# A change to a kernel

A Trainium2 kernel in raw Bass. Each change is traced through the code before it is run; then its result is given, and at the end why.

## The inputs

From the reference program:

~~~python
D_MODEL = 1024
BATCH = 1
SEQ = 512
DEPTH = 1
HEAD_DIM = 64
A_HEADS = 4
IDX_HEADS = 8
IDX_DIM = 32
DSA_TOPK_MAX = 256
B_HEADS = 4
B_KV_HEADS = 2
WINDOW = 128
C_HEADS = 4
MOBA_BLOCK = 256
MOBA_TOPK = 3
MOBA_Q_CHUNK = 64
D_HEADS = 4
Q_BLOCK = 128
N_BRANCH = 4
BRANCH_WIDTH = 4 * HEAD_DIM
PEER_HEADS = 8
N_KEYS = 128
N_EXPERTS = N_KEYS * N_KEYS
PEER_QDIM = 128
PEER_TOPK = 16
PEER_CHUNK = 128
LN_EPS = 1e-5
NEG_INF = -1e30
DEEPNORM_ALPHA = (2 * DEPTH) ** 0.25
DEEPNORM_BETA = (8 * DEPTH) ** -0.25
IN_WIDTHS = (
    A_HEADS * HEAD_DIM, HEAD_DIM, HEAD_DIM,
    IDX_HEADS * IDX_DIM, IDX_DIM, IDX_HEADS,
    B_HEADS * HEAD_DIM, B_KV_HEADS * HEAD_DIM, B_KV_HEADS * HEAD_DIM,
    C_HEADS * HEAD_DIM, C_HEADS * HEAD_DIM, C_HEADS * HEAD_DIM,
    D_HEADS * HEAD_DIM, D_HEADS * HEAD_DIM, D_HEADS * HEAD_DIM,
    N_BRANCH * D_MODEL,
)
IN_COLS = sum(IN_WIDTHS)
V_COLUMN_GROUPS = (2, 8, 11, 14)
kernel_name = 'hybrid_dsa_swa_moba_stickbreak_peer'
def setup_inputs(seed: int = 0) -> dict:
    key = jax.random.key(seed)
    ks = jax.random.split(key, 13)
    nrm = lambda k, shape: jax.random.normal(k, shape, jnp.float32)
    x = nrm(ks[0], (BATCH, SEQ, D_MODEL))
    bounds = np.concatenate([[0], np.cumsum(IN_WIDTHS)])
    col_scale = np.ones((IN_COLS,), np.float32)
    for gi in V_COLUMN_GROUPS:
        col_scale[bounds[gi]:bounds[gi + 1]] = DEEPNORM_BETA
    w_in = nrm(ks[1], (DEPTH, D_MODEL, IN_COLS)) * (D_MODEL ** -0.5) * jnp.asarray(col_scale)
    w_branch = nrm(ks[2], (DEPTH, N_BRANCH, BRANCH_WIDTH, D_MODEL)) * (BRANCH_WIDTH ** -0.5 * DEEPNORM_BETA)
    w_out = nrm(ks[3], (DEPTH, D_MODEL, D_MODEL)) * (D_MODEL ** -0.5 * DEEPNORM_BETA)
    attn_sinks = 0.5 * nrm(ks[4], (DEPTH, B_HEADS))
    ln1_g = 1.0 + 0.02 * nrm(ks[5], (DEPTH, D_MODEL))
    ln1_b = 0.02 * nrm(ks[6], (DEPTH, D_MODEL))
    peer_wq = nrm(ks[7], (DEPTH, D_MODEL, PEER_HEADS * PEER_QDIM)) * (D_MODEL ** -0.5)
    peer_subkeys = nrm(ks[8], (DEPTH, PEER_HEADS, 2, N_KEYS, PEER_QDIM // 2)) * ((PEER_QDIM // 2) ** -0.5)
    peer_u = nrm(ks[9], (DEPTH, N_EXPERTS, D_MODEL)) * (D_MODEL ** -0.5 * DEEPNORM_BETA)
    peer_v = nrm(ks[10], (DEPTH, N_EXPERTS, D_MODEL)) * ((PEER_HEADS * PEER_TOPK) ** -0.5 * DEEPNORM_BETA)
    ln2_g = 1.0 + 0.02 * nrm(ks[11], (DEPTH, D_MODEL))
    ln2_b = 0.02 * nrm(ks[12], (DEPTH, D_MODEL))
    return {'x': x, 'w_in': w_in, 'w_branch': w_branch, 'w_out': w_out, 'attn_sinks': attn_sinks,
            'ln1_g': ln1_g, 'ln1_b': ln1_b, 'peer_wq': peer_wq, 'peer_subkeys': peer_subkeys,
            'peer_u': peer_u, 'peer_v': peer_v, 'ln2_g': ln2_g, 'ln2_b': ln2_b}
def setup_inputs(seed=0):
    import zlib
    import numpy as np
    out = dict(_drawn_inputs(seed))
    spreads = {}
    factors = {'attn_sinks': 8.0,
     'ln1_g': 2.697,
     'ln1_b': 2.731,
     'peer_wq': 4.89,
     'peer_subkeys': 4.872,
     'peer_u': 5.183,
     'peer_v': 4.875,
     'ln2_g': 2.827,
     'ln2_b': 2.887}
    for name, (base, spread) in spreads.items():
        noise = np.random.default_rng([zlib.crc32(name.encode()), seed]).standard_normal(out[name].shape)
        drawn = base * np.exp(spread * noise) if base else spread * noise
        out[name] = jnp.asarray(drawn.astype(out[name].dtype))
    for name, factor in factors.items():
        out[name] = (out[name] * factor).astype(out[name].dtype)
    return out
~~~

## The kernel

This version passes the check below. Parts that the changes do not touch are left out, as marked.

~~~python
import concourse.bass as bass
from concourse import mybir
F32 = mybir.dt.float32
F32R = mybir.dt.float32r
U32 = mybir.dt.uint32
ALU = mybir.AluOpType
ACT = mybir.ActivationFunctionType
P = 128
S = 512
NT = S // P
DM = 1024
KC = DM // P
# ... lines 13 to 19 left out
NK = 128
# ... lines 21 to 31 left out
U_OUT = N_ATT + N_MERGE
U_WQ = U_OUT + KC
U_EXP = U_WQ + KC
U_VAL = U_EXP + P
U_END = U_VAL + P
RAW = 4
# ... lines 38 to 41 left out
DT = S - P
# ... lines 43 to 50 left out
GATE_GROUP, GELU_GROUP = 16, 4
# ... lines 52 to 58 left out
    b, at = divmod(k - FIRST_UNITS, ROUTE_UNITS + MARK_UNITS)
# ... lines 60 to 77 left out
V_UNITS = {2: (9, 0), 7: (4, 1), 8: (5, 2), 13: (10, 3), 14: (11, 4), 20: (4, 5)}
# ... lines 79 to 90 left out
def filled_by(s):
    return 4 if s < -1 else KC + (KC * N_FILL - KC) * (s + 1) // N_ITEM
def units_in(s):
    return range(N_FIRST + (filled_by(s - 1) if s >= 0 else 0) // KC, N_FIRST + filled_by(s) // KC)
# ... lines 95 to 102 left out
def col_at(kt):
    return S * kt - P * kt * (kt - 1) // 2
def peer_block(nc, xT, x_rows, w_units, u_units, v_rows, u_rows, sinks, ln1_g, ln1_b, subk, ln2_g, ln2_b,
               gelu_d, gate_d, out):
    base = 16512
    def at(name, kb, shape, dt=F32):
        return nc.alloc_sbuf_tensor_at(name, shape, dt, offset=base + int(kb * 1024))
    raw = at("raw", 0, [P, RAW, DM])
    w_hi = at("w_hi", 16, [P, RAW, DM], F32R)
    w_lo = at("w_lo", 32, [P, RAW, DM], F32R)
    tok_hi = at("tok_hi", 48, [P, KC, S], F32R)
    tok_lo = at("tok_lo", 64, [P, KC, S], F32R)
    R = 80
    projT = at("projT", R + 0, [P, 12, S])
    v_tok = at("v_tok", R + 24, [P, 6, NT, P])
    gates = at("gates", R + 36, [P, 16, S])
    y = at("y", R + 68, [P, 8, S])
    x_raw = at("x_raw", R + 68, [P, KC, S])
    row = [at(f"row{i}", R + 84 + 4 * i, [P, 2, S]) for i in range(2)]
    ls = [at(f"ls{i}", R + 92 + 4 * i, [P, 2, S]) for i in range(2)]
    bias = ls[0]
    colw = [at(f"colw{i}", R + 100 + 4 * i, [P, 2, S]) for i in range(2)]
    tmp = at("tmp", R + 108, [P, 2, S])
    dist = at("dist", R + 113, [P, S])
    dist_w = at("dist_w", R + 115, [P, 2 * P])
    dist_a = at("dist_a", R + 116, [P, 1280])
    ident = at("ident", R + 121, [P, P])
    neg_after = at("neg_after", R + 121.5, [P, P])
    neg_ones = at("neg_ones", R + 122, [P, P])
    seen = at("seen", R + 122.5, [P, P])
    hide = at("hide", R + 123, [P, P])
    unseen = at("unseen", R + 123.5, [P, P])
    iota = at("iota", R + 124, [P, P])
    small = at("small", R + 124.5, [P, 160])
    mx, nbias, rsum, esink, rinv = (small[:, 8 * i:8 * i + 8].rearrange("p (a t) -> p a t", a=2) for i in range(5))
    top8 = small[:, 40:48]
    sink_t = small[:, 48:52]
    sink8 = small[:, 52:56]
    stats = small[:, 56:104].rearrange("p (t a s) -> p t a s", t=4, a=2)
    mean_var = small[:, 104:112].rearrange("p (t s) -> p t s", t=4)
    var_eps = small[:, 112:116]
# ... lines 144 to 151 stand in the diff
    y_lo = [at(f"y_lo{g}", R + kb, [P, S], F32R) for g, kb in enumerate((12, 14, 18, 20, 22, 26, 28, 30))]
    x_tok = at("x_tok", R + 68, [P, NT, DM])
    m_hi = at("m_hi", R + 84, [P, KC, S], F32R)
    m_lo = at("m_lo", R + 100, [P, KC, S], F32R)
    prod = [at("prod0", R + 24, [P, S]), at("prod1", R + 16, [P, S]),
            at("prod2", R + 116, [P, S]), at("prod3", R + 118, [P, S])]
    ln_g = at("ln_g", R + 0, [P, DM])
    ln_b = at("ln_b", R + 4, [P, DM])
    sk_raw = at("sk_raw", R + 8, [P, EH, 2 * NK])
    sk_hi = at("sk_hi", R + 16, [P, EH, 2 * NK], F32R)
    sk_lo = at("sk_lo", R + 24, [P, EH, 2 * NK], F32R)
    q_hi = at("q_hi", R + 84, [P, EH, S], F32R)
    q_lo = at("q_lo", R + 100, [P, EH, S], F32R)
    sub = at("sub", R + 36, [P, NT, 2 * EH * NK])
    cand = at("cand", R + 0, [P, EH, 10, 8])
    s_top = at("s_top", R + 8, [P, EH, 2, EK])
    i_top = at("i_top", R + 9, [P, EH, 2, EK], U32)
    c_top = at("c_top", R + 10, [P, EH, EK])
    c_pos = at("c_pos", R + 10.5, [P, EH, EK], U32)
    c_row = at("c_row", R + 11, [P, EH * EK])
    c_col = at("c_col", R + 11.5, [P, EH * EK])
    c_line, c_low, c_eight = (at(f"c_part{i}", R + 4 + 0.5 * i, [P, EH * EK], U32) for i in range(3))
    c_last, c_second, c_other = (at(f"c_part{i}", R + 4 + 0.5 * i, [P, EH * EK]) for i in range(3, 6))
    pick = at("pick", R + 12, [P, 3, P])
    g_T = at("g_T", R + 14.5, [P, P])
    g_sum = at("g_sum", R + 15.5, [P, 2, EH])
    match = at("match", R + 0, [P, 4, 4, P])
    left = at("left", R + 16, [P, 4, 4, P])
    right = at("right", R + 24, [P, 4, 4, P])
    gelu_t = at("gelu_t", R + 32, [P, 2, DT])
    stage = [at(f"stage{i}", R + 84 + 16 * i, [P, P, TOK]) for i in range(2)]
    eid = at("eid", R + 121.5, [P, P], U32)
# ... lines 184 to 196 left out
    ps = nc.alloc_psum_tensor("ps", [P, 8, S], F32)
# ... lines 198 to 207 left out
    item_scores, item_read, t_full, t_read_act, t_read_dve, vt_full, vt_read = (sem(n) for n in (
        "item_scores", "item_read", "t_full", "t_read_act", "t_read_dve", "vt_full", "vt_read"))
    nbias_set, exp_done, sink_exp, probs_set = (sem(n) for n in ("nbias_set", "exp_done", "sink_exp", "probs_set"))
    abs_set, stick_exp, stick_ln, softplus_set, keep_hi_set, keep_lo_set, signs_set, weight_exp = (sem(n) for n in (
        "abs_set", "stick_exp", "stick_ln", "softplus_set", "keep_hi_set", "keep_lo_set", "signs_set", "weight_exp"))
# ... lines 213 to 251 left out
    with nc.Block() as block:
# ... lines 253 to 330 left out
        def _(pool):
# ... lines 332 to 417 left out
            for t in range(NT - 1):
                times_g(t, ln2_gt, norm2_set, scaled2_set)
                pool.wait_ge(scaled2_set, t + 1)
                pool.tensor_tensor(x_tok[:, t, :], x_tok[:, t, :], ln2_bt[:], ALU.add).then_inc(out_set, 1)
        @block.scalar
        def _(act):
            def split_hi(n):
# ... lines 425 to 427 left out
                act.activation(w_hi[:, n % RAW, :], raw[:, n % RAW, :], ACT.Copy).then_inc(hi_done, 1)
            def projected(n):
                kind, k = UNITS[n]
                act.wait_ge(unit_done, n + 1)
                act.activation(projT[:, k, :] if kind == "proj" else gates[:, k, :], ps[:, n % 2, :], ACT.Copy)\
                    .then_inc(bank_read, 1)
            def v_to_tokens(n):
                act.wait_ge(vt_full, V_ORDER.index(n) + 1)
                act.activation(v_tok[:, V_UNITS[n][1]], ps[:, n % 2, :].rearrange("p (t c) -> p t c", t=NT),
                               ACT.Copy).then_inc(vt_read, 1)
            def relu_scores(first):
                for s in range(first, first + 4):
                    act.wait_ge(score_full, s + 1)
                    if s >= 2:
                        act.wait_ge(idx_added, s - 1)
                    n = (s // IH + 2) * P
                    act.activation(tmp[:, s % 2, :n], index_bank(s)[:, :n], ACT.Relu, scale=IDX_SCALE)\
                        .then_inc(relu_done, 1)
            def exponents(s):
                kind, i, n = kind_of(s), s % 4, keys_of(kind_of(s), s % 4)[1]
                if kind != "D":
                    act.wait_ge(nbias_set, soft_item(s) + 1)
                    for ab in range(2):
                        act.activation(row[s % 2][:, ab, :n], row[s % 2][:, ab, :n], ACT.Exp, scale=SCALE,
                                       bias=nbias[:, ab, i:i + 1], accum_out=rsum[:, ab, i:i + 1]).then_inc(exp_done, 1)
                    if kind == "B":
                        for ab in range(2):
                            h = HEADS[2 * (s // 4) + ab][1]
                            act.activation(esink[:, ab, i:i + 1], sink_t[:, h:h + 1], ACT.Exp,
                                           bias=nbias[:, ab, i:i + 1]).then_inc(sink_exp, 1)
                else:
                    if s - 8 >= 2:
                        act.wait_ge(t_read_dve, s - 8 - 1)
                    act.wait_ge(item_scores, 2 * (s + 1))
                    act.activation(ls[s % 2][:, :, :n], ps[:, 2:4, :n], ACT.Abs).then_inc(abs_set, 1)
                    act.wait_ge(abs_set, s - 8 + 1)
                    act.activation(ls[s % 2][:, :, :n], ls[s % 2][:, :, :n], ACT.Exp, scale=-SCALE).then_inc(stick_exp, 1)
# ... lines 465 to 473 stand in the diff
                    act.wait_ge(t_full, s + 1)
                    if s >= 2:
                        act.wait_ge(pv_done, 2 * (s - 1))
                    act.activation(colw[s % 2][:, :, :n], ps[:, 4:6, :n], ACT.Copy).then_inc(t_read_act, 1)
                else:
                    act.wait_ge(t_read_dve, s - 8 + 1)
                    act.activation(colw[s % 2][:, :, :n], colw[s % 2][:, :, :n], ACT.Exp).then_inc(weight_exp, 1)
            def unit(n):
                if n + HI_AHEAD < U_END:
                    split_hi(n + HI_AHEAD)
                projected(n)
            act.preload_act_table_set("natural_log_exp_and_others")
            split_hi(0)
            for c in range(0, KC, 2):
                act.wait_ge(x_in[c // 2], 16)
                act.activation(tok_hi[:, c:c + 2, :], x_raw[:, c:c + 2, :], ACT.Copy).then_inc(x_hi, 1)
            for n in range(1, HI_AHEAD):
                split_hi(n)
            act.wait_ge(const_in, 16)
            for n in range(N_FIRST):
                unit(n)
                if n == N_IDX - 1:
                    act.wait_ge(bank_read, N_IDX)
                    for r in range(0, P, ID):
                        act.dma_start(projT[r:r + ID, 8, :], projT[HD:HD + ID, 9, :]).then_inc(kidx_in, 16)
                if n == N_IDX:
                    v_to_tokens(2)
                if n >= N_IDX:
                    relu_scores(4 * (n - N_IDX))
            v_to_tokens(7)
            v_to_tokens(8)
            act.wait_ge(consts, 1)
            act.activation(after_r[:], neg_after[:], ACT.Copy).then_inc(signs_set, 1)
            act.activation(ones_r[:], neg_ones[:], ACT.Copy).then_inc(signs_set, 1)
# ... lines 508 to 519 stand in the diff
                    act.wait_ge(y_set, p + 1)
                    act.activation(y_hi[pair_slot(p)][:], y[:, pair_slot(p), :], ACT.Copy).then_inc(y_hi_set, 1)
            act.activation(gates[:, 0:4, :], gates[:, 0:4, :], ACT.Sigmoid).then_inc(sig_kept, 1)
            act.wait_ge(pv_done, 2 * N_ITEM)
            act.activation(y_hi[pair_slot(7)][:], ps[:, 7, :], ACT.Copy).then_inc(y_hi_set, 1)
            late = 0
            for k, (kind, c) in enumerate(MERGE):
                n = N_ATT + k
                if k > 0:
                    split_hi(n + HI_AHEAD)
                if kind == "gate":
                    act.wait_ge(unit_done, n + 1)
                    act.wait_ge(merge_step, 4 * (c // 4 - NH) + 1)
                    act.activation(gates[:, c - 16, :], ps[:, late % 2, :], ACT.Sigmoid).then_inc(bank_read, 1)
                    late += 1
                elif c + 1 < NH:
                    act.activation(gates[:, 4 * c + 4:4 * c + 8, :], gates[:, 4 * c + 4:4 * c + 8, :], ACT.Sigmoid)\
                        .then_inc(sig_kept, 1)
            for n in range(U_OUT, U_WQ - HI_AHEAD):
                split_hi(n + HI_AHEAD)
            act.wait_ge(sk_in, 32)
            act.wait_ge(m_set, KC)
            act.activation(sk_hi[:], sk_raw[:], ACT.Copy).then_inc(sk_hi_set, 1)
            def root(t, var_sem, std_sem):
                act.wait_ge(var_sem, t + 1)
                act.activation(stdev[:, t:t + 1], var_eps[:, t:t + 1], ACT.Sqrt).then_inc(std_sem, 1)
            def hT_high(t):
                act.wait_ge(hT_full, t + 1)
                act.activation(tok_hi[:, :, t * P:(t + 1) * P],
                               ps[:, 2 * t:2 * t + 2, :].rearrange("p a (c q) -> p (a c) q", c=4), ACT.Copy)\
                    .then_inc(hT_hi, 1)
            root(0, var_set, std_set)
            root(1, var_set, std_set)
# ... lines 553 to 562 left out
            for h in range(EH):
# ... lines 564 to 567 left out
                act.activation(q_hi[:, h, :], ps[:, h, :], ACT.Copy).then_inc(q_hi_set, 1)
            for f in range(16):
                act.wait_ge(sub_full, f + 1)
                act.activation(sub[:, f // 4, S * (f % 4):S * (f % 4) + S], ps[:, 2 + f % 4, :], ACT.Copy)\
                    .then_inc(sub_set, 1)
            def gelu_of(j):
                act.wait_ge(unit_done, U_EXP + j + 1)
                kept = j - (P - KEPT)
                if kept >= 0:
                    to = gelu_in[kept // GELU_GROUP][:, kept % GELU_GROUP, :]
                    act.activation(to, ps[:, j % 2, 0:DT], ACT.Gelu).then_inc(bank_read, 1)
# ... lines 579 to 587 left out
            def scale_match(q):
# ... lines 589 to 591 left out
                for t in range(4):
                    tok = slice(4 * quad + t, 4 * quad + t + 1)
                    ins = act.activation(right[:, s, t, :], match[:, s, t, :], ACT.Copy, scale=g_T[:, tok])
                ins.then_inc(right_act, 1)
            def take_gates(q):
# ... lines 597 to 600 left out
                act.activation(stage[body % 2][:, :, 4 * quad:4 * quad + 4],
                               ps[:, 2 + q % 3, :].rearrange("p (t j) -> p j t", t=4), ACT.Copy).then_inc(gate_read, 1)
# ... lines 603 to 638 left out
            def gh_high(j):
# ... lines 640 to 642 left out
                act.activation(gh_hi[:, j % 4, :], gh[:, j % 2, :], ACT.Copy).then_inc(gh_hi_set, 1)
# ... lines 644 to 662 left out
        def _(dve):
# ... lines 664 to 677 left out
            for s in range(3 * IH):
# ... lines 679 to 685 left out
                else:
                    ins = dve.scalar_tensor_tensor(acc, tmp[:, s % 2, :n], w, acc, ALU.mult, ALU.add)
                ins.then_inc(idx_added, 1)
                dve.wait_ge(idx_added, s + 1)
                if h == IH - 1:
                    link(dve.tensor_tensor(dist_a[:, o + n - P:o + n], dist_a[:, o + n - P:o + n], unseen[:], ALU.add))
            def choose_keys(r):
# ... lines 693 to 697 left out
                if r % (TOPK // 8) == TOPK // 8 - 1:
                    link(dve.tensor_scalar(left_over, left_over, 0.5 * (TAKEN + UNSEEN), BIG, ALU.is_gt, ALU.mult))
                    link(dve.tensor_tensor(left_over, left_over, dist[:, S - n:S], ALU.add))
            def scores(s):
                kind, i, p = kind_of(s), s % 4, s // 4
                n = keys_of(kind, i)[1]
                if kind != "D":
                    if i == 0 or kind == "A":
# ... lines 706 to 708 left out
                        for ab in range(2):
                            slope = SLOPE[kind][HEADS[2 * p + ab][1]]
                            ins = dve.tensor_scalar(bias[:, ab, :src.shape[1]], src, -slope / SCALE, None, ALU.mult)
                        link(ins)
                    width = {"A": n, "B": 2 * P, "C": S}[kind]
                    if s >= 2:
                        dve.wait_ge(t_full, s - 1)
                    dve.wait_ge(item_scores, 2 * (s + 1))
                    for ab in range(2):
                        ins = dve.tensor_tensor_reduce(
                            out=row[s % 2][:, ab, :n], in0=ps[:, 2 + ab, :n], in1=bias[:, ab, width - n:width], scale=1.0,
                            scalar=-3.0e38, op0=ALU.add, op1=ALU.max, accum_out=mx[:, ab, i:i + 1])
                    ins.then_inc(item_read, 1)
                    dve.wait_ge(item_read, s + 1)
                    if kind == "B":
                        for ab in range(2):
                            h = HEADS[2 * p + ab][1]
                            ins = dve.tensor_scalar(nbias[:, ab, i:i + 1], mx[:, ab, i:i + 1], sink8[:, h:h + 1], -SCALE,
                                                    ALU.max, ALU.mult)
                    else:
                        ins = dve.tensor_scalar(nbias[:, :, i], mx[:, :, i], -SCALE, None, ALU.mult)
                    ins.then_inc(nbias_set, 1)
                else:
                    dve.wait_ge(abs_set, s - 8 + 1)
                    dve.tensor_scalar(tmp[:, :, :n], ps[:, 2:4, :n], SCALE, None, ALU.mult).then_inc(item_read, 1)
                    dve.wait_ge(item_read, s + 1)
            def scores_end(s):
                kind, i = kind_of(s), s % 4
                n = keys_of(kind, i)[1]
                if kind != "D":
                    dve.wait_ge(exp_done, 2 * (soft_item(s) + 1))
                    if kind == "B":
                        dve.wait_ge(sink_exp, 2 * (s - 16 + 1))
                        link(dve.tensor_tensor(rsum[:, :, i], rsum[:, :, i], esink[:, :, i], ALU.add))
                    link(dve.reciprocal(rinv[:, :, i], rsum[:, :, i]))
                    for ab in range(2):
                        dve.tensor_scalar(row[s % 2][:, ab, :n], row[s % 2][:, ab, :n], rinv[:, ab, i:i + 1],
                                          None, ALU.mult).then_inc(probs_set, 1)
                else:
                    last = slice(i * P, (i + 1) * P)
                    softplus, logs = row[s % 2], ls[s % 2]
                    dve.wait_ge(t_full, s - 1)
                    dve.wait_ge(stick_ln, s - 8 + 1)
                    link(dve.scalar_tensor_tensor(softplus[:, :, :n], tmp[:, :, :n], 0.0, logs[:, :, :n],
                                                  ALU.max, ALU.add))
                    dve.tensor_tensor(softplus[:, :, last], softplus[:, :, last],
                                      seen[:].unsqueeze(1).to_broadcast([P, 2, P]), ALU.mult).then_inc(softplus_set, 1)
# ... lines 756 to 762 stand in the diff
            def weights(s):
                if kind_of(s) != "D":
                    return
# ... lines 766 to 772 stand in the diff
                dve.tensor_copy(y[:, pair_slot(p), :], ps[:, 6 + p % 2, :]).then_inc(y_set, 1)
            def y_low(p, y_):
                dve.wait_ge(y_hi_set, p + 1)
                dve.tensor_tensor(y_lo[pair_slot(p)][:], y_, y_hi[pair_slot(p)][:].bitcast(F32), ALU.subtract)\
                    .then_inc(y_lo_set, 1)
            r = 0
# ... lines 779 to 786 stand in the diff
                    for _ in range(CHOICES[s] if s < len(CHOICES) else 0):
                        choose_keys(r)
# ... lines 789 to 794 stand in the diff
            for c in range(KC):
                for k, n in enumerate((2, 3, 1, 0)):
                    if k < 3:
                        dve.wait_ge(branch_full, 3 * c + k + 1)
                    else:
                        dve.wait_ge(unit_done, N_ATT + MERGE.index(("branch", c)) + 1)
                    if c < NH:
                        dve.wait_ge(sig_kept, c + 1)
                    else:
                        dve.wait_ge(bank_read, N_ATT + 4 * (c - NH) + n + 1)
                    slot = (4 * c + n) % 16
                    dve.tensor_tensor(prod[n][:], branch_bank(c, n), gates[:, slot, :], ALU.mult).then_inc(prod_set, 1)
                dve.wait_ge(prod_set, 4 * c + 4)
                dve.tensor_tensor(prod[0][:], prod[0][:], prod[1][:], ALU.add).then_inc(merge_step, 1)
                dve.wait_ge(merge_step, 4 * c + 1)
                dve.tensor_tensor(prod[2][:], prod[2][:], prod[3][:], ALU.add).then_inc(merge_step, 1)
                dve.wait_ge(merge_step, 4 * c + 2)
                dve.tensor_tensor(prod[0][:], prod[0][:], prod[2][:], ALU.add).then_inc(merge_step, 1)
                dve.wait_ge(merge_step, 4 * c + 3)
                dve.tensor_copy(m_hi[:, c, :], prod[0][:]).then_inc(merge_step, 1)
                dve.wait_ge(merge_step, 4 * c + 4)
                dve.tensor_tensor(m_lo[:, c, :], prod[0][:], m_hi[:, c, :].bitcast(F32), ALU.subtract).then_inc(m_set, 1)
                dve.wait_ge(m_set, c + 1)
            def norm(t, add, var_sem, std_sem, done, meanwhile=lambda: None, on_act=False):
                z, one = x_tok[:, t, :], slice(t, t + 1)
                add(t)
                dve.bn_stats(stats[:, t, 0], x_tok[:, t, 0:S])
                link(dve.bn_stats(stats[:, t, 1], x_tok[:, t, S:DM]))
                link(dve.bn_aggr(mean_var[:, t], stats[:, t]))
                dve.tensor_scalar(var_eps[:, one], mean_var[:, t, 1:2], EPS, None, ALU.add).then_inc(var_sem, 1)
                meanwhile()
                dve.wait_ge(std_sem, t + 1)
                link(dve.reciprocal(rstd[:, one], stdev[:, one]))
                link(dve.tensor_scalar(newton[:, one], var_eps[:, one], rstd[:, one], rstd[:, one], ALU.mult, ALU.mult))
                link(dve.tensor_scalar(newton[:, one], newton[:, one], -0.5, 1.5, ALU.mult, ALU.add))
# ... lines 830 to 837 left out
            def plus_b(t, b_tile, scaled, done):
                dve.wait_ge(scaled, t + 1)
                dve.tensor_tensor(x_tok[:, t, :], x_tok[:, t, :], b_tile[:], ALU.add).then_inc(done, 1)
            def last_tile(g_tile, b_tile, done):
                link(dve.tensor_tensor(x_tok[:, NT - 1, :], x_tok[:, NT - 1, :], g_tile[:], ALU.mult))
                dve.tensor_tensor(x_tok[:, NT - 1, :], x_tok[:, NT - 1, :], b_tile[:], ALU.add).then_inc(done, 1)
# ... lines 844 to 848 left out
            def add_sum(t):
                z = x_tok[:, t, :]
                link(dve.scalar_tensor_tensor(
                    z.rearrange("p (a n) -> p a n", a=2), z.rearrange("p (a n) -> p a n", a=2), ALPHA,
                    ps[:, 2 * t:2 * t + 2, :], ALU.mult, ALU.add))
# ... lines 854 to 884 left out
            def dot(e):
                dve.wait_ge(u_in[e % U_SLOTS], 16 * (e // U_SLOTS + 1))
                dve.tensor_tensor_reduce(
                    out=u_got[e % U_SLOTS][:], in0=u_got[e % U_SLOTS][:], in1=ps[:, 6:8, :].rearrange("p a n -> p (a n)"), scale=1.0, scalar=0.0,
                    op0=ALU.mult, op1=ALU.add, accum_out=h_own[:, e:e + 1]).then_inc(dot_done, 1)
            def fma(e):
# ... lines 891 to 894 left out
                else:
                    dve.wait_ge(fma_done, e - 1)
                    dve.scalar_tensor_tensor(own[e % 2][:], v_got[e % V_SLOTS][:], w_own[:, e:e + 1], own[e % 2][:],
                                             ALU.mult, ALU.add).then_inc(fma_done, 1)
            def route(b, dots_here=lambda: None):
# ... lines 900 to 920 left out
                dve.tensor_tensor(cand[:, :, 0:2, :].rearrange("p h a c -> p h (a c)"),
                                  s1[:, :, 0:1].to_broadcast([P, EH, EK]), s2, ALU.add)
                dve.tensor_tensor(cand[:, :, 2:9, :], s1[:, :, 1:8].unsqueeze(3).to_broadcast([P, EH, 7, 8]),
                                  s2[:, :, 0:8].unsqueeze(2).to_broadcast([P, EH, 7, 8]), ALU.add)
                settled(dve.tensor_tensor(cand[:, :, 9, :], s1[:, :, 8:16], s2[:, :, 0:1].to_broadcast([P, EH, 8]),
                                          ALU.add))
# ... lines 927 to 952 left out
                dve.scalar_tensor_tensor(c_row[:], c_line[:], -1.0, c_last[:], ALU.add, ALU.max)
# ... lines 954 to 959 left out
                for p, rank in ((0, c_row), (1, c_col)):
# ... lines 961 to 966 left out
                    settled(dve.tensor_reduce(pick[:, p, :], hot, mybir.AxisListType.X, ALU.add))
                    dots_here()
                if b == 0:
                    dve.scalar_tensor_tensor(eid[:], pick[:, 0, :], float(NK), pick[:, 1, :], ALU.mult, ALU.add)\
# ... lines 971 to 973 left out
                settled(dve.tensor_reduce(g_sum[:, 0, :], g, mybir.AxisListType.X, ALU.add))
                settled(dve.reciprocal(g_sum[:, 1, :], g_sum[:, 0, :]))
                to = g_own if b == 0 else pick[:, 2, :]
                dve.tensor_tensor(to[:].rearrange("p (h k) -> p h k", h=EH), g,
# ... lines 978 to 1014 left out
            def add_ffn(t):
                if t == 0:
                    z = x_tok[:, 0, :]
                    dve.wait_ge(fma_done, P)
                    link(dve.scalar_tensor_tensor(z, z, ALPHA, own[0][:], ALU.mult, ALU.add))
                    link(dve.tensor_tensor(z, z, own[1][:], ALU.add))
# ... lines 1021 to 1080 left out
        def _(pe):
# ... lines 1082 to 1085 left out
            def project(n, bank):
                wait_lo(pe, n)
                s = n % RAW
                tokens = slice(P, S) if n >= U_EXP else slice(0, S)
                to = ps[:, bank, 0:DT] if n >= U_EXP else ps[:, bank, :]
                for c in range(KC):
                    cols = slice(c * P, (c + 1) * P)
                    last = three(to, w_hi[:, s, cols], w_lo[:, s, cols], tok_hi[:, c, tokens], tok_lo[:, c, tokens],
                                 c == 0, c == KC - 1)
                last.then_inc(unit_done, 1)
# ... lines 1096 to 1103 left out
            def v_to_tokens(n):
                pe.wait_ge(bank_read, n + 1)
                for t in range(NT):
                    last = pe.transpose(ps[:, n % 2, t * P:(t + 1) * P], projT[:, V_UNITS[n][0], t * P:(t + 1) * P],
                                        ident[:])
                last.then_inc(vt_full, 1)
            def index_scores(first):
                pe.wait_ge(kidx_in, 4 * 16)
                for s in range(first, first + 4):
                    t, h = s // IH + 1, s % IH
                    rows = slice(ID * (h % 4), ID * (h % 4) + ID)
# ... lines 1115 to 1117 left out
                              projT[rows, 8, :(t + 1) * P], start=True, stop=True).then_inc(score_full, 1)
            def scores(s):
                kind, i, p = kind_of(s), s % 4, s // 4
                tile_ = slice(i * P, (i + 1) * P)
                q_slot = SET[kind] + p % 2
                k_slot = SET[kind] + 2 + (p % 2 if kind in "CD" else 0)
                pe.wait_ge(bank_read, QK_DONE[kind])
                if s == 0:
                    pe.wait_ge(relu_done, 3 * IH)
                else:
                    pe.wait_ge(item_read, s)
                k0, n = keys_of(kind, i)
                for kt in range(i + 1 if kind == "D" else 1):
                    for ab in range(2):
                        rows = slice(HD * ab, HD * ab + HD)
                        q, k = projT[rows, q_slot, :], projT[rows, k_slot, :]
                        if kind == "D":
                            ins = pe.matmul(ps[:, 2 + ab, kt * P:(kt + 1) * P], k[:, kt * P:(kt + 1) * P], q[:, tile_],
                                            start=True, stop=True)
                        else:
                            ins = pe.matmul(ps[:, 2 + ab, :n], q[:, tile_], k[:, k0:k0 + n], start=True, stop=True)
                        if kind != "D" or kt == i:
                            ins.then_inc(item_scores, 1)
            def wait_t_read(s):
                if kind_of(s) == "D":
                    pe.wait_ge(t_read_dve, s - 8 + 1)
                else:
                    pe.wait_ge(t_read_act, soft_item(s) + 1)
            def weights(s):
                kind, i = kind_of(s), s % 4
                if s >= 1:
                    wait_t_read(s - 1)
                if kind == "D":
# ... lines 1151 to 1163 stand in the diff
                        for j in range(keys_of(kind, i)[1] // P):
                            block_ = slice(j * P, (j + 1) * P)
                            last = pe.transpose(ps[:, 4 + ab, block_], row[s % 2][:, ab, block_], ident[:])
                last.then_inc(t_full, 1)
            def outputs(s):
                kind, i, p = kind_of(s), s % 4, s // 4
                if i == 0 and p >= 2:
                    pe.wait_ge(y_set, p - 1)
                if kind == "D":
                    pe.wait_ge(weight_exp, s - 8 + 1)
                else:
                    pe.wait_ge(t_read_act, soft_item(s) + 1)
                chunk = V_CHUNK[kind] + (p % 2 if kind in "CD" else 0)
                k0, n = keys_of(kind, i)
                for j in range(n // P):
                    for ab in range(2):
                        c0 = 0 if kind == "A" else HD * ab
                        ins = pe.matmul(ps[HD * ab:HD * ab + HD, 6 + p % 2, i * P:(i + 1) * P],
                                        v_tok[:, chunk, k0 // P + j, c0:c0 + HD], colw[s % 2][:, ab, j * P:(j + 1) * P],
                                        start=j == 0, stop=j == n // P - 1)
                        if j == n // P - 1:
                            ins.then_inc(pv_done, 1)
            def branch(c, b):
                n = N_ATT + MERGE.index(("branch", c))
                pe.wait_ge(lo_done, n + 1)
                pe.wait_ge(y_lo_set, {2: 2, 3: 4, 1: 6, 0: 8}[b])
                if c == 0 and b in (2, 3):
                    pe.wait_ge(bank_read, N_ATT)
                elif c == 0:
                    pe.wait_ge(item_read, N_ITEM)
                elif c == 1 and b in (2, 3):
                    wait_t_read(N_ITEM - 1)
# ... lines 1196 to 1201 left out
                for c2 in range(2):
                    g = 2 * b + c2
                    cols = slice(g * P, (g + 1) * P)
                    last = three(branch_bank(c, b), w_hi[:, n % RAW, cols], w_lo[:, n % RAW, cols],
                                 y_hi[g][:], y_lo[g][:], c2 == 0, c2 == 1)
                last.then_inc(unit_done if b == 0 else branch_full, 1)
            def first_unit():
                pe.wait_ge(hi_done, 1)
                for c in range(KC):
                    if c % 2 == 0:
                        pe.wait_ge(x_hi, c // 2 + 1)
                    cols = slice(c * P, (c + 1) * P)
# ... lines 1214 to 1218 left out
                for c in range(KC):
                    if c % 2 == 0:
                        pe.wait_ge(x_lo, c // 2 + 1)
                    last = pe.matmul(ps[:, 0, :], w_hi[:, 0, c * P:(c + 1) * P], tok_lo[:, c, :],
                                     start=False, stop=c == KC - 1)
                last.then_inc(unit_done, 1)
            first_unit()
            for n in range(N_FIRST):
                if n > 0:
                    att_unit(n)
                if n == N_IDX:
                    pe.wait_ge(consts, 1)
                    v_to_tokens(2)
                if n >= N_IDX:
                    index_scores(4 * (n - N_IDX))
            v_to_tokens(7)
            v_to_tokens(8)
            filled = [0]
            def fill_to(count):
                while filled[0] < count:
                    k, c = divmod(filled[0], KC)
                    n = N_FIRST + k
                    if c == 0:
                        att_ready(n)
                        wait_lo(pe, n)
                    cols = slice(c * P, (c + 1) * P)
                    last = three(ps[:, n % 2, :], w_hi[:, n % RAW, cols], w_lo[:, n % RAW, cols],
                                 tok_hi[:, c, :], tok_lo[:, c, :], c == 0, c == KC - 1)
                    filled[0] += 1
                    if c == KC - 1:
                        last.then_inc(unit_done, 1)
                        if n - 1 in V_UNITS and n - 1 >= N_FIRST:
                            v_to_tokens(n - 1)
            fill_to(filled_by(-2))
# ... lines 1253 to 1263 stand in the diff
            for b in (2, 3, 1):
                branch(1, b)
            branch(0, 0)
            late = 0
            for k, (kind, c) in enumerate(MERGE):
                n = N_ATT + k
                if kind == "gate":
                    pe.wait_ge(bank_read, max(N_ATT + late - 1, N_ATT))
                    if late < 2:
                        pe.wait_ge(merge_step, 4 * 2 + 1)
                    project(n, late % 2)
                    late += 1
                    continue
                for b in {0: (), 1: (0,)}.get(c, (2, 3, 1, 0)):
                    branch(c, b)
            def add_tile(n, t, l_hi, l_lo, start, stop, column):
                s = n % RAW
                tile_ = slice(column * P, (column + 1) * P)
                h = [(ps[:, 2 * t + a, :], w_hi[:, s, a * S:a * S + S], w_lo[:, s, a * S:a * S + S]) for a in range(2)]
                for o, wh, wl in h:
                    pe.matmul(o, l_hi[:, tile_], wh, start=start, stop=False)
                    pe.matmul(o, l_hi[:, tile_], wl, start=False, stop=False)
                for o, wh, wl in h:
                    last = pe.matmul(o, l_lo[:, tile_], wh, start=False, stop=stop)
                return last
            def last_units(first, tiles, ready, operands, full, between, before=0):
                for t in tiles:
                    for k in range(RAW):
                        n = first + k
                        if t == tiles[0]:
                            wait_lo(pe, n)
                            ready(k)
                        last = add_tile(n, t, *operands(k), False, k == RAW - 1, t - before)
                        if t == NT - 1:
                            last.then_inc(unit_done, 1)
                        between(t, k)
                    if t < NT - 1:
                        last.then_inc(full, 1)
            def transpose_h(t):
                pe.wait_ge(h_set, t + 1)
                for c in range(KC):
                    last = pe.transpose(ps[:, 2 * t + c // 4, (c % 4) * P:(c % 4 + 1) * P],
                                        x_tok[:, t, c * P:(c + 1) * P], ident[:])
                last.then_inc(hT_full, 1)
            def project_half(n, bank, half):
                if half == 0:
                    pe.wait_ge(lo_done, n + 1)
                tokens = slice(half * S // 2, (half + 1) * S // 2)
                for c in range(KC):
                    cols = slice(c * P, (c + 1) * P)
                    last = three(ps[:, bank, tokens], w_hi[:, n % RAW, cols], w_lo[:, n % RAW, cols],
                                 tok_hi[:, c, tokens], tok_lo[:, c, tokens], c == 0, c == KC - 1)
                if half == 1:
                    last.then_inc(unit_done, 1)
            pe.wait_ge(bank_read, N_ATT + 16)
            for c in range(RAW):
                pe.wait_ge(lo_done, U_OUT + c + 1)
                pe.wait_ge(m_set, c + 1)
                for t in ((0, 3, 1, 2) if c == 0 else range(NT)):
                    if c == 0 and t == 1:
                        pe.wait_ge(merge_step, 4 * (KC - 1) + 1)
                    last = add_tile(U_OUT + c, t, m_hi[:, c, :], m_lo[:, c, :], c == 0, False, t)
                last.then_inc(unit_done, 1)
# ... lines 1327 to 1343 left out
            for f in range(16):
# ... lines 1345 to 1347 left out
                for a in range(2):
                    h = 2 * (f % 4) + a
                    tile_ = slice(t * P, (t + 1) * P)
                    last = three(ps[:, 2 + f % 4, 2 * NK * a:2 * NK * a + 2 * NK], q_hi[:, h, tile_], q_lo[:, h, tile_],
                                 sk_hi[:, h, :], sk_lo[:, h, :], True, True)
                last.then_inc(sub_full, 1)
# ... lines 1354 to 1357 left out
            def turn_picks(b):
                pe.wait_ge(pick_set, b + 1)
                for k in range(3):
                    last = pe.transpose(ps[:, 5, k * P:(k + 1) * P], pick[:, k, :], ident[:])
                last.then_inc(pickT_full, 1)
            def gates_of(q):
# ... lines 1364 to 1368 left out
                for t in range(4):
                    last = pe.matmul(ps[:, 2 + q % 3, t * P:(t + 1) * P], left[:, s, t, :], right[:, s, t, :],
                                     start=True, stop=True)
                last.then_inc(gate_full, 1)
# ... lines 1373 to 1385 left out
            def value_unit(j):
# ... lines 1387 to 1389 left out
                for t in range(1, NT):
                    last = add_tile(n, t, gh_hi[:, j % 4, :], gh_lo[:, j % 4, :], j == 0, False, t - 1)
                last.then_inc(unit_done, 1)
# ... lines 1393 to 1454 left out
~~~

## The check

Each version is built for the chip and then run in the instruction-level simulator with its race detector on. The run must end, and the outputs must be finite and agree with the reference within bounds. A version can fail by a data race, a semaphore race, a deadlock, NaN or inf, wrong values, a read of memory that it has not written, or a refusal by the build. The simulator fills memory that was never written with NaN and refuses most reads of bytes that still belong to an earlier tile.

## Change 1, to the kernel above

~~~diff
--- before.py
+++ after.py
@@ -144,8 +144,8 @@
     stdev = small[:, 116:120]
     rstd = small[:, 120:124]
     newton = small[:, 124:128]
-    keep_hi = at("keep_hi", R + 68, [P, 2, S], F32R)
-    keep_lo = at("keep_lo", R + 72, [P, 2, S], F32R)
+    keep_hi = [at(f"keep_hi{i}", R + 52 + 4 * i, [P, 2, S], F32R) for i in range(2)]
+    keep_lo = [at(f"keep_lo{i}", R + 60 + 4 * i, [P, 2, S], F32R) for i in range(2)]
     after_r = at("after_r", R + 112, [P, P], F32R)
     ones_r = at("ones_r", R + 112.5, [P, P], F32R)
     y_hi = [at(f"y_hi{g}", R + kb, [P, S], F32R) for g, kb in enumerate((32, 34, 0, 2, 4, 6, 8, 10))]
@@ -465,9 +465,9 @@
                     act.wait_ge(stick_exp, s - 8 + 1)
                     act.activation(ls[s % 2][:, :, :n], ls[s % 2][:, :, :n], ACT.Ln, bias=1.0).then_inc(stick_ln, 1)
                     act.wait_ge(softplus_set, s - 8 + 1)
-                    if s - 8 >= 1:
-                        act.wait_ge(t_full, s)
-                    act.activation(keep_hi[:, :, :n], row[s % 2][:, :, :n], ACT.Copy).then_inc(keep_hi_set, 1)
+                    if s - 8 >= 2:
+                        act.wait_ge(t_full, s - 1)
+                    act.activation(keep_hi[s % 2][:, :, :n], row[s % 2][:, :, :n], ACT.Copy).then_inc(keep_hi_set, 1)
             def weights(s):
                 n = keys_of(kind_of(s), s % 4)[1]
                 if kind_of(s) != "D":
@@ -508,12 +508,12 @@
             for s in range(-1, N_ITEM):
                 if s + 1 < N_ITEM:
                     exponents(s + 1)
-                if s >= 0:
-                    weights(s)
                 for n in units_in(s):
                     unit(n)
                     if n - 1 in V_UNITS and n - 1 >= N_FIRST:
                         v_to_tokens(n - 1)
+                if s >= 0:
+                    weights(s)
                 if s == N_ITEM - 1:
                     split_hi(N_ATT + HI_AHEAD)
                 for p in Y_SPLIT.get(s, ()):
@@ -756,7 +756,7 @@
                     link(dve.scalar_tensor_tensor(logs[:, :, :n], tmp[:, :, :n], 0.0, logs[:, :, :n],
                                                   ALU.min, ALU.subtract))
                     dve.wait_ge(keep_hi_set, s - 8 + 1)
-                    dve.tensor_tensor(keep_lo[:, :, :n], softplus[:, :, :n], keep_hi[:, :, :n].bitcast(F32),
+                    dve.tensor_tensor(keep_lo[s % 2][:, :, :n], softplus[:, :, :n], keep_hi[s % 2][:, :, :n].bitcast(F32),
                                       ALU.subtract).then_inc(keep_lo_set, 1)
                     link(dve.tensor_tensor(logs[:, :, last], logs[:, :, last],
                                            hide[:].unsqueeze(1).to_broadcast([P, 2, P]), ALU.add))
@@ -766,7 +766,9 @@
                 n = keys_of("D", s % 4)[1]
                 dve.wait_ge(t_full, s + 1)
                 dve.wait_ge(pv_done, 2 * (s - 1))
-                dve.tensor_tensor(colw[s % 2][:, :, :n], ps[:, 4:6, :n], ls[s % 2][:, :, :n], ALU.add)\
+                sums = ps[:, 4:6, :].rearrange("p a (u b q) -> p b (a u) q", u=2, b=2)
+                dve.tensor_tensor(colw[s % 2][:, :, :n].rearrange("p b (k q) -> p b k q", q=P), sums[:, :, :n // P, :],
+                                  ls[s % 2][:, :, :n].rearrange("p b (k q) -> p b k q", q=P), ALU.add)\
                     .then_inc(t_read_dve, 1)
             def store_y(p):
                 dve.wait_ge(pv_done, 2 * (4 * p + 4))
@@ -779,8 +781,6 @@
             for s in range(-1, N_ITEM):
                 if s + 1 < N_ITEM:
                     scores(s + 1)
-                if s >= 0:
-                    weights(s)
                 if s >= 5 and s % 4 == 1:
                     store_y(s // 4 - 1)
                 if s >= 0:
@@ -789,6 +789,8 @@
                         r += 1
                 if s + 1 < N_ITEM:
                     scores_end(s + 1)
+                if s >= 0:
+                    weights(s)
                 for p in Y_SPLIT.get(s, ()):
                     y_low(p, y[:, pair_slot(p), :])
             y_low(7, ps[:, 7, :])
@@ -1151,13 +1153,12 @@
                     if s == 8:
                         pe.wait_ge(signs_set, 2)
                     pe.wait_ge(keep_lo_set, s - 8 + 1)
-                    for ab in range(2):
-                        for kt in range(i + 1):
-                            to = ps[:, 4 + ab, kt * P:(kt + 1) * P]
-                            for k2 in range(kt, i + 1):
-                                signs, keys = (after_r if k2 == kt else ones_r)[:], slice(k2 * P, (k2 + 1) * P)
-                                pe.matmul(to, signs, keep_hi[:, ab, keys], start=k2 == kt, stop=False)
-                                last = pe.matmul(to, signs, keep_lo[:, ab, keys], start=False, stop=k2 == i)
+                    for kt in range(i + 1):
+                        to = ps[:, 4 + kt // 2, 2 * P * (kt % 2):2 * P * (kt % 2) + 2 * P].rearrange("p (b q) -> p b q", b=2)
+                        for k2 in range(kt, i + 1):
+                            signs, keys = (after_r if k2 == kt else ones_r)[:], slice(k2 * P, (k2 + 1) * P)
+                            pe.matmul(to, signs, keep_hi[s % 2][:, :, keys], start=k2 == kt, stop=False)
+                            last = pe.matmul(to, signs, keep_lo[s % 2][:, :, keys], start=False, stop=k2 == i)
                 else:
                     pe.wait_ge(probs_set, 2 * (soft_item(s) + 1))
                     for ab in range(2):
@@ -1253,11 +1254,11 @@
             for s in range(-1, N_ITEM):
                 if s + 1 < N_ITEM:
                     scores(s + 1)
+                fill_to(filled_by(s))
                 if s >= 0:
                     weights(s)
                     if s >= 1:
                         outputs(s - 1)
-                fill_to(filled_by(s))
             for b in (2, 3, 1):
                 branch(0, b)
             outputs(N_ITEM - 1)
~~~

### Trace

1. Hunks in order.
   - Allocation: `keep_hi` and `keep_lo` become two-buffer lists at R+52/R+56 and R+60/R+64. That is inside `gates` (R+36 to R+68), slots 8 to 15.
   - ACT `exponents`: the wait before `keep_hi` is now `t_full >= s - 1` from item 10 on, into buffer `s % 2`.
   - ACT loop: units and V transposes come before `weights(s)`.
   - DVE `scores_end`: writes `keep_lo[s % 2]`.
   - DVE `weights`: reads banks 4 and 5 through a new view.
   - DVE loop: `weights(s)` moves behind `scores_end(s + 1)`.
   - PE `weights` for D: one 256-column matmul covers both heads, bank `4 + kt // 2`.
   - PE loop: `fill_to` moves ahead of `weights` and `outputs`.

2. Space: each buffer is 2·512·4 = 4096 bytes, so the four fill R+52 to R+68 exactly, with no growth. The question is who else uses gates slots 8 to 15 while D runs. `s - 8` and `s - 16` place D at items 8 to 15 and B from 16. Slots are written by `projected(n)` for gate units. The UNITS list is left out. `V_UNITS` ends at 20, consistent with 21 projection units followed by 16 gates, so N_FILL would be 28. Then `filled_by(15)` = 8 + 216·16//32 = 116, or 14 units, n up to 22. That touches only about slots 0 and 1. Slot 8 would be unit 29, needing 168 steps, reached at s = 23. If gates come in slot order, D is long finished.

3. Are those later gate writes ordered behind the D reads? The PE reads of item 15 end with `t_full` 16. ACT has passed `t_full >= 17` in `weights(16)`, well before s = 23. PE waited on `keep_lo_set`, so DVE's writes are covered as well.

4. Reuse of the pair. ACT item 10 writes `keep_hi[0]`, last read by PE `weights(8)` (`t_full` 9), and the wait is `t_full >= 9`. Item 15 waits for 14, which is `weights(13)`. Items 8 and 9 have no predecessor. For DVE, `dve.wait_ge(t_full, s - 1)` heads the D arm, giving 9 for item 10. DVE's own read of `keep_hi[0]` for item 8 is covered because PE waited `keep_lo_set` before raising `t_full` 9. The halves match.

5. PSUM layout. For kt = 0, 1, 2, 3 the output is bank 4 columns 0:256, bank 4 256:512, bank 5 0:256, bank 5 256:512, each ordered (b, q). The moving operand `keep_hi[s % 2][:, :, keys]` is [128, 2, 128], or 256 columns, within one bank. The DVE view has strides b = 128, (a u) = 256 and q = 1. a at 512 and u at 256 merge, so key block k of head b sits at 256k + 128b, exactly where PE wrote. For item 8, n = 128 and the slice takes one block. For item 11, n = 512 takes four. Nothing unwritten is read.

6. Accumulation flags: kt = 0 runs to `stop` before kt = 1 starts in the same bank. The Trainium skill's PSUM page says a start clears bits, not data, over the bank. The closed group keeps its sums. Each group uses the same 256 columns throughout.

7. Operand legality: `tensor_tensor` with three free dimensions already occurs in `cand[:, :, 2:9, :]`. Only one input is in PSUM, and the output is fp32 SBUF. `colw` and `ls` sliced to n split as (k q), with n a multiple of 128.

8. Can the new order deadlock? For iteration s on ACT, `exponents(s + 1)` in D needs `t_read_dve` for item s−1, `softplus_set` for s+1 and `t_full >= s`. PE `weights(s - 1)` is in its previous iteration. DVE `weights(s - 1)` is at the end of its previous iteration, and `scores_end(s + 1)` now precedes DVE `weights(s)`. All are reachable.

9. PE then fills. `v_to_tokens(n - 1)` needs `bank_read` n from ACT's units, which sit after `exponents(s + 1)` and before ACT `weights(s)`. The old `t_full >= s` of item s (one higher) would have required PE `weights(s)` first; the relaxed one does not. A partly filled next unit needs reads from unit n−2 and its V transpose, both done by ACT ahead of `weights(s)`. The bodies of `att_ready` and `wait_lo` are left out. PE `weights(s)` follows, then DVE `weights(s)`, then ACT's Exp. The cycle is absent.

10. `outputs(s - 1)` needs ACT `weights(s - 1)`, in ACT's previous iteration. `dve.wait_ge(pv_done, 2 * (s - 1))` needs `outputs(s - 2)`, issued by PE in iteration s−1. `store_y(0)` at s = 5 needs `outputs(3)`, in PE iteration 4. All precede.

11. First and last trips: at s = −1 PE does `scores(0)`, fills to 8, with no weights. ACT does `exponents(0)` and then unit N_FIRST. At s = 31 everything is filled before `weights(31)`, and `branch(0, b)` still follows `outputs(30)`.

12. Do earlier fills let ACT overwrite a projT slot still being read? `scores(s + 1)` still precedes the fill on PE. Matmuls complete in program order by the Trainium skill's TensorE page, so `unit_done` covers those score reads. `y_hi` over projT and v_tok still comes after ACT `weights(s)`.

13. Banks 4 and 5: `wait_t_read(s - 1)` stays at the head of PE `weights`. Item 8 waits on `t_read_act`, item 16 on `t_read_dve` 8.

14. `ls` on DVE: `bias = ls[0]`, and `scores(16)` writes it in iteration 15. DVE `weights(14)` reads `ls[0]` at the end of iteration 14. Formerly `scores_end(15)` with its linked waits lay between; now no printed wait does, and lines 706 to 708 are left out. Is it a race? It is a write after a read on one engine. The VectorE page says the queue is strict FIFO and the next op does not start until the pipe empties, while its warning concerns a read after a write. A held write would not start before the read has finished. `weights(15)` reads `ls[1]`, untouched. The ACT side is covered by `stick_ln`. This remains the narrowest spot if the detector demands a semaphore there.

15. `ls` on ACT: item 10's Abs into `ls[0]` waits `t_read_dve >= 1`, which is DVE `weights(8)`. `tmp` is written by `scores(s + 1)` and consumed in `scores_end(s + 1)`; `weights` does not use it.

16. Weighing: buffer parity, PSUM addresses and wait counts agree, and the three queues were moved consistently. Residual risks are the unprinted gate order and the same-queue write of `bias` after `weights(14)`. The riskiest new access is `keep_hi` inside `gates`, closed by ACT's `t_full` waits long before slot 8 is filled. A pass is forecast.

Verdict before the run: it passes the check (chance of passing: 74 in 100).

### Result

The version passed the check. It also gave the right result on a Trainium2 chip.

## Why change 1 passed

A near version deadlocked:

~~~text
DeadlockException: Deadlock detected!
simulate(): machine quiescent with 20 timeline(s) still parked — deadlock:
  core 0 I-10335: parked on SemWait { wait: SyncWait { sync_type: semaphore, id: 133, ant_name: Some("vt_read"), wait_mode: sem_ge_imm, wait_value: Some(6), wait_reg: None }, receive_overhead_ns: 12 }
  core 0 I-1125: parked on SemWait { wait: SyncWait { sync_type: semaphore, id: 115, ant_name: Some("hi_done"), wait_mode: sem_ge_imm, wait_value: Some(25), wait_reg: None }, receive_overhead_ns: 35 }
[cut]
~~~

From that version to this one:

~~~diff
--- before.py
+++ after.py
@@ -145,6 +145,6 @@
     rstd = small[:, 120:124]
     newton = small[:, 124:128]
-    keep_hi = at("keep_hi", R + 68, [P, 2, S], F32R)
-    keep_lo = at("keep_lo", R + 72, [P, 2, S], F32R)
+    keep_hi = [at(f"keep_hi{i}", R + 52 + 4 * i, [P, 2, S], F32R) for i in range(2)]
+    keep_lo = [at(f"keep_lo{i}", R + 60 + 4 * i, [P, 2, S], F32R) for i in range(2)]
     after_r = at("after_r", R + 112, [P, P], F32R)
     ones_r = at("ones_r", R + 112.5, [P, P], F32R)
@@ -466,7 +466,7 @@
                     act.activation(ls[s % 2][:, :, :n], ls[s % 2][:, :, :n], ACT.Ln, bias=1.0).then_inc(stick_ln, 1)
                     act.wait_ge(softplus_set, s - 8 + 1)
-                    if s - 8 >= 1:
-                        act.wait_ge(t_full, s)
-                    act.activation(keep_hi[:, :, :n], row[s % 2][:, :, :n], ACT.Copy).then_inc(keep_hi_set, 1)
+                    if s - 8 >= 2:
+                        act.wait_ge(t_full, s - 1)
+                    act.activation(keep_hi[s % 2][:, :, :n], row[s % 2][:, :, :n], ACT.Copy).then_inc(keep_hi_set, 1)
             def weights(s):
                 n = keys_of(kind_of(s), s % 4)[1]
@@ -757,5 +757,5 @@
                                                   ALU.min, ALU.subtract))
                     dve.wait_ge(keep_hi_set, s - 8 + 1)
-                    dve.tensor_tensor(keep_lo[:, :, :n], softplus[:, :, :n], keep_hi[:, :, :n].bitcast(F32),
+                    dve.tensor_tensor(keep_lo[s % 2][:, :, :n], softplus[:, :, :n], keep_hi[s % 2][:, :, :n].bitcast(F32),
                                       ALU.subtract).then_inc(keep_lo_set, 1)
                     link(dve.tensor_tensor(logs[:, :, last], logs[:, :, last],
@@ -1158,6 +1158,6 @@
                         for k2 in range(kt, i + 1):
                             signs, keys = (after_r if k2 == kt else ones_r)[:], slice(k2 * P, (k2 + 1) * P)
-                            pe.matmul(to, signs, keep_hi[:, :, keys], start=k2 == kt, stop=False)
-                            last = pe.matmul(to, signs, keep_lo[:, :, keys], start=False, stop=k2 == i)
+                            pe.matmul(to, signs, keep_hi[s % 2][:, :, keys], start=k2 == kt, stop=False)
+                            last = pe.matmul(to, signs, keep_lo[s % 2][:, :, keys], start=False, stop=k2 == i)
                 else:
                     pe.wait_ge(probs_set, 2 * (soft_item(s) + 1))
~~~

The easiest break is the new queue order. PE now runs `fill_to(filled_by(s))` before `weights(s)`, while ACT runs `exponents(s + 1)` before its units and `v_to_tokens`. With one buffer, the near version's ACT waited `t_full >= s + 1` for item s + 1, and only PE `weights(s)` gives that. PE could be stuck in the fill, waiting for ACT's V copy.

The message shows one queue parked on `vt_read` 6, the count that the copy for V unit 20 brings. Taking N_FILL = 29 and N_FIRST = 9, the likely stop is s = 13. PE's target is 106 steps, and step 104 begins unit 22, in unit 20's bank. ACT copies V unit 20 only after `unit(21)` in its iteration 13, behind `exponents(14)`, which waited `t_full` 14 from `weights(13)`. `hi_done` 25 is likely a queue starved behind ACT.

Now `act.wait_ge(t_full, s - 1)` asks item 14 for 13, given by `weights(12)` one PE iteration earlier. The looser wait is safe because `keep_hi[s % 2]` and `keep_lo[s % 2]` were last read by item s − 2, which that count covers. The rule comes from the code: a wait that ACT meets before serving a copy that the fill needs must be met by work not queued behind the fill. The printed part of the message fits this cycle: it shows the wait on `vt_read`, while ACT's wait on `t_full` is not among its printed lines.

The trace in hindsight. The forecast was right. Step 9 decided it: it saw that the old wait "would have required PE `weights(s)` first; the relaxed one does not". Step 4 proved that two buffers allow the relaxation.

Step 14 is false where it says "The VectorE page says the queue is strict FIFO and the next op does not start until the pipe empties". Strict FIFO stands on the TensorE and PSUM pages, and the VectorE page adds that "A next op that is not held starts earlier".

The result settles its doubt about `bias` after `weights(14)` for this check; the chip run gave the right result too. Steps 2 and 3 rested on a guessed unit order and N_FILL, and step 9 on the left-out `att_ready` and `wait_lo`.

To carry over. When filler work moves ahead of a step on one queue, check every wait that the filler's partner queue meets before serving it. A single buffer's reuse wait may need that very step, and a second buffer lets the wait look one item further back.
